# A change to a kernel

A Trainium2 kernel in Tile. Each change is traced through the code before it is run; then its result is given, and at the end why.

## The inputs

From the reference program:

~~~python
D_MODEL = 1024
BATCH = 1
SEQ = 512
DEPTH = 2
DEC_BATCH = 8
DEC_SEQ = 8
PAST_LEN = 2048
PAGE_SIZE = 128
N_META = 16
MIX_WIDTH = D_MODEL
SB_HEADS = 8
SB_WIDTH = MIX_WIDTH // 2
SB_HEAD_DIM = SB_WIDTH // SB_HEADS
SB_BIAS_INIT = -6.0
Q_BLOCK = 128
POOL_WINDOWS = (2, 4, 8, 16)
POOL_GROUPS = len(POOL_WINDOWS)
POOL_WIDTH = MIX_WIDTH // 2
POOL_GROUP_DIM = POOL_WIDTH // POOL_GROUPS
POOL_CTX = max(POOL_WINDOWS) - 1
LRU_WIDTH = D_MODEL
LRU_BLOCKS = 8
LRU_BLOCK_DIM = LRU_WIDTH // LRU_BLOCKS
LRU_CONV = 4
LRU_C = 8.0
FFN_DIM = 2816
FFN_CONV = 3
LN_EPS = 1e-5
DN_ALPHA = (2.0 * DEPTH) ** 0.25
DN_BETA = (8.0 * DEPTH) ** -0.25
N_SB_LAYERS = (DEPTH + 1) // 2
N_LRU_LAYERS = DEPTH // 2
kernel_name = 'hybrid_stickbreak_pool_rglru_convffn_step'
~~~

The reference program's inputs, by name, type and shape:

~~~text
x_prompt: float32 [1, 512, 1024]
x_sample: float32 [8, 8, 1024]
cache_sb_k: float32 [1, 160, 128, 8, 64]
cache_sb_v: float32 [1, 160, 128, 8, 64]
page_table: int32 [8, 16]
state_pool: float32 [1, 8, 15, 512]
state_lru_conv: float32 [1, 8, 3, 1024]
state_lru_h: float32 [1, 8, 1024]
state_ffn_conv: float32 [2, 8, 2, 2816]
meta_tokens: float32 [16, 1024]
sb_w_in: float32 [1, 1024, 2048]
sb_logit_bias: float32 [1, 8]
sb_w_out: float32 [1, 1024, 1024]
pool_w: float32 [1, 4, 128, 128]
pool_scale: float32 [1, 512]
lru_w_in: float32 [1, 1024, 2048]
lru_conv_w: float32 [1, 4, 1024]
lru_conv_b: float32 [1, 1024]
lru_w_a: float32 [1, 8, 128, 128]
lru_b_a: float32 [1, 1024]
lru_w_x: float32 [1, 8, 128, 128]
lru_b_x: float32 [1, 1024]
lru_lambda: float32 [1, 1024]
lru_w_out: float32 [1, 1024, 1024]
ffn_w_up: float32 [2, 1024, 5632]
ffn_conv_w: float32 [2, 3, 2816]
ffn_conv_b: float32 [2, 2816]
ffn_w_down: float32 [2, 2816, 1024]
ln_g: float32 [2, 2, 1024]
ln_b: float32 [2, 2, 1024]
~~~

## The kernel

This version passes the check below. Parts that the changes do not touch are left out, as marked.

~~~python
from contextlib import ExitStack, nullcontext
from collections import deque
from functools import partial
from itertools import chain
import concourse.bass as bass
import concourse.tile as tile
from concourse import mybir
from concourse._compat import with_exitstack
F32 = mybir.dt.float32
F32R = mybir.dt.float32r
BF16 = mybir.dt.bfloat16
I32 = mybir.dt.int32
AF = mybir.ActivationFunctionType
OP = mybir.AluOpType
PSUM = bass.MemoryType.PSUM
D = 1024
KB = 8
NMETA, SEQ = 16, 512
TP = NMETA + SEQ
NS, TS = 8, 8
T = TP + NS * TS
HEADS, HD = 8, 64
PAGE, NPAGES = 128, 16
FFN = 2816
FB = FFN // 128
LGROUPS = ((0, 3), (3, 8))
GROUPS = ((0, 8), (8, 16), (16, 22))
CW = 296
CH = ((0, CW), (CW, T))
SKIP = 14
CH2 = ((SKIP, CW), (CW, T))
ALPHA = 4.0 ** 0.25
EPS = 1e-5
NEG = -1e30
ORDER = ('w0 r0 r1 r2 r3 p0 g0 p1 B01 g1 r4 p2 r5 p3 E01 B23 g2 g3 w1 p4 r6 p5 E23 B45 r7 g4 p6 g5 p7 E45 B67 g6 g7 E67 '
         'o0 o1 o2 o3 o4 o5 o6 o7')
NR = 2
HPS, HPN, HP = 400, 200, 10
KEPT = 3
LAG = 2
STEP = 3.5
HQ, EP = 19, 14
PRO = 6
JOINT = 4
WINDOWS = (2, 4, 8, 16)
CTX = 15
BW = 3 + TP + NS * 11
XW = TP + NS * (1 + TS)
CX = ((0, XW // 2), (XW // 2, XW))
_SM = {}
# ... lines 51 to 55 left out
NSM = _n
_CN = {}
# ... lines 58 to 61 left out
NCN = _n
@with_exitstack
def trunk(ctx: ExitStack, tc: tile.TileContext, I, O):
    nc = tc.nc
    pe, act, dve, pool, sp = nc.tensor, nc.scalar, nc.vector, nc.gpsimd, nc.sync
    con = ctx.enter_context(tc.tile_pool(name="con", bufs=1))
    wp = ctx.enter_context(tc.tile_pool(name="wp", bufs=3))
    xo = ctx.enter_context(tc.tile_pool(name="xo", bufs=8))
    hq = ctx.enter_context(tc.tile_pool(name="hq", bufs=HQ))
    lp = ctx.enter_context(tc.tile_pool(name="lp", bufs=1))
    sm = con.tile([128, NSM], F32, name="sm")
    ident = con.tile([128, 128], F32, name="ident")
    pti = con.tile([1, NS * NPAGES], I32, name="pti")
    nhb = con.tile([128, 10], F32, name="nhb")
    def smc(k, i):
        a = _SM[k][0] + i
        return sm[:, a:a + 1]
    def smr(k):
        return sm[:, _SM[k][0]:_SM[k][1]]
    zero = con.tile([128, 1], F32, name="zero")
    dve.memset(zero, 0.0)
    junk = con.tile([128, 1], F32, name="junk")
    ones = con.tile([128, 128], F32, name="ones")
    dve.memset(ones, 1.0 / D)
    def split(h, l, src, le=None):
        act.activation(h, src, AF.Copy)
        (le or dve).tensor_tensor(l, src, h.bitcast(F32), op=OP.subtract)
    wcfg = {"n": 0, "pools": [(wp, "whl")], "dma": sp}
    def weights(src, nk, le=None, parts=1, between=None):
        raw = wp.tile([128, 1024], F32, tag="wraw", name="wraw", bufs=2)
        wpool, tag = wcfg["pools"][wcfg["n"] % len(wcfg["pools"])]
        wcfg["n"] += 1
        w = wpool.tile([128, 2, 1024], F32R, tag=tag, name="whl")
        step = nk * 128 // parts
        for i in range(parts):
            if len(src.shape) == 3:
                wcfg["dma"].dma_start(raw[:, :nk * 128].rearrange("p (b n) -> p b n", b=src.shape[1]), src)
            else:
                wcfg["dma"].dma_start(raw[:, i * step:i * step + step], src[:, i * step:i * step + step])
        for i in range(parts):
            c = slice(i * step, i * step + step)
            split(w[:, 0, c], w[:, 1, c], raw[:, c], le)
            if between is not None:
                between(i)
        return w
    def mm3(ps, w, xh, xl, lo, hi, nk, k0=0, k1=None):
        n = 3 * k0
        k1 = nk if k1 is None else k1
        for wi, x in ((0, xh), (1, xh), (0, xl)):
            for k in range(k0, k1):
                s = slice(k * 128, (k + 1) * 128)
                pe.matmul(ps, lhsT=w[:, wi, s], rhs=x[k][:, lo:hi],
                          start=(n == 0), stop=(n == 3 * nk - 1))
                n += 1
    def blk(name, dt=F32):
        return hq.tile([128, T], dt, tag="q", name=name)
    def pairA(pfx, i, n=T):
        return (xo.tile([128, XW], F32R, tag="xh", name=f"{pfx}h{i}")[:, :n],
                xo.tile([128, XW], F32R, tag="xl", name=f"{pfx}l{i}")[:, :n])
    def tilesA(pfx):
        t = [pairA(pfx, i) for i in range(KB)]
        return [a for a, _ in t], [b for _, b in t]
    def tilesB(pfx):
        return ([blk(f"{pfx}h{i}", F32R) for i in range(KB)], [blk(f"{pfx}l{i}", F32R) for i in range(KB)])
    rr = {0: [lp.tile([128, CW], F32, name=f"r0_{m}") for m in range(KB)]}
    psum, lpool = {}, {0: lp}
    class Residual:
        def __init__(self, wsrc, nk, ih, il, gain, ln, last=False, chunks=CH, keep=3):
            self.__dict__.update(wsrc=wsrc, nk=nk, ih=ih, il=il, gain=gain, ln=ln, last=last, chunks=chunks, keep=keep)
            self.w = {}
            self.pend = deque()
            self.c, self.rest, self.first, self.s, self.dev = {}, {}, {}, {}, {}
            self.xh = self.xl = None
        def x(self, ci, m):
            lo, hi = self.chunks[ci]
            return rr[ci][m][:, lo - CH[ci][0]:hi - CH[ci][0]]
        def lt(self, ci, tag):
            lo, hi = self.chunks[ci]
            tag += str(ci)
            return lpool[ci].tile([128, CH[ci][1] - CH[ci][0]], F32, tag=tag, name=tag, bufs=2 if tag[:2] == "sq" else 1)[:, :hi - lo]
        def ps(self, ci, name):
            lo, hi = self.chunks[ci]
            return psum["l"](name)[:, :hi - lo]
        def mms(self, ci):
# ... lines 146 to 148 left out
            for n, m in enumerate(range(KB) if ci == 0 else range(KB - 1, -1, -1)):
                w = self.w.pop(m, None)
                if w is None:
                    w = weights(self.wsrc[m], nk)
                if ci == 0 and m >= KB - self.keep:
                    self.w[m] = w
                p = psum["d"]("pr")[:, :hi - lo]
                mm3(p, w, self.ih, self.il, lo, hi, nk, 0, nk // 2)
                yield 0.19 * nk, 0.09 * nk
                mm3(p, w, self.ih, self.il, lo, hi, nk, nk // 2, nk)
                if prev is not None:
                    prev()
                prev = partial(self.post, ci, m, p, n)
                yield 0.19 * nk, 0.09 * nk
            self.finish(ci, prev)
        def both(self, nj):
# ... lines 165 to 167 left out
            seq += [(m, 1) for m in range(KB - 1, nj - 1, -1)]
            late = deque()
            for m, ci in seq:
                lo, hi = self.chunks[ci]
                if m not in ws:
                    ws[m] = weights(self.wsrc[m], nk)
                p = psum["d"]("pr")[:, :hi - lo]
                for k in (0, nk // 2):
                    mm3(p, ws[m], self.ih, self.il, lo, hi, nk, k, nk // 2 if k == 0 else nk)
                    if seen[0] == KB:
                        self.pop(late.popleft())
                if prev is not None:
                    prev()
                prev = partial(self.post, ci, m, p, seen[ci])
                seen[ci] += 1
                if ci:
                    del ws[m]
                if (m, ci) == (KB - 1, 0):
                    late.extend([1, 1, 2, 2] + [1] * (2 * (KB - nj) - 4))
# ... lines 187 to 189 left out
        def finish(self, ci, prev):
            self.pend.append(prev)
            self.pend.append(partial(self.stats, ci))
            for m in range(KB):
                self.pend.append(partial(self.urgent, HPN, self.norm, ci, m))
        def urgent(self, n, f, *args):
            with tc.high_priority(n):
                f(*args)
        def post(self, ci, m, p, n):
            x = self.x(ci, m)
            dve.scalar_tensor_tensor(x, x, self.gain, p, op0=OP.mult, op1=OP.add)
            if n == 0:
                self.c[ci] = [self.lt(ci, t) for t in ("S1", "S2")]
                self.rest[ci] = []
                q = self.ps(ci, "sh")
                pe.matmul(q, lhsT=ones, rhs=x, start=True, stop=True)
                self.s[ci] = q
                if "hold" not in psum:
                    self.s[ci] = self.lt(ci, "s")
                    act.activation(self.s[ci], q, AF.Copy)
            S1, S2 = self.c[ci]
            dve.scalar_tensor_tensor(x, self.s[ci], -float(KB), x, op0=OP.mult, op1=OP.add)
# ... lines 212 to 216 left out
            act.activation(sq, x, AF.Square)
            if self.last and ci == 1 and n >= KB - NR:
                self.rest[ci].append((x, sq))
            else:
                dve.tensor_tensor(S1, self.first.pop(ci, S1), x, op=OP.add)
                pool.tensor_tensor(S2, S2, sq, op=OP.add)
        def stats(self, ci):
            S1, S2 = self.c[ci]
            del self.s[ci]
            mu, q2 = self.ps(ci, "mu"), self.ps(ci, "q2")
            rest = self.rest[ci]
            for p, S, k in ((mu, S1, 0), (q2, S2, 1)):
                for i, r in enumerate([S] + [x[k] for x in rest]):
                    pe.matmul(p, lhsT=ones, rhs=r, start=i == 0, stop=i == len(rest))
            self.c[ci] = mu, q2
            self.urgent(HPS, self.deviation, ci, S1, S2)
        def deviation(self, ci, S1, S2):
            mu, q2 = self.c[ci]
            act.activation(S1, mu, AF.Square)
            act.activation(junk, mu[:, :1], AF.Abs_reciprocal_sqrt, scale=0.0, bias=ones[:, :1])
            self.dev[ci] = dve.scalar_tensor_tensor(S2, q2, EPS, S1, op0=OP.add, op1=OP.subtract)
            act.activation(S1, S2, AF.Abs_reciprocal_sqrt)
            t = self.lt(ci, "sq")
            dve.scalar_tensor_tensor(t, S1, -0.5, S1, op0=OP.mult, op1=OP.mult)
            dve.tensor_tensor(t, t, S2, op=OP.mult)
            dve.scalar_tensor_tensor(q2, t, 1.5, S1, op0=OP.add, op1=OP.mult)
            if not self.last and self.xh is None:
                self.xh, self.xl = tilesB("x")
        def norm(self, ci, m):
            lo, hi = self.chunks[ci]
            mu, rs = self.c[ci]
            x = self.x(ci, m)
            g, b = smc("lng", self.ln * 8 + m), smc("lnb", self.ln * 8 + m)
            with tc.issue_after(self.dev[ci].ins):
                dve.tensor_tensor(x, x, mu, op=OP.subtract)
            dve.scalar_tensor_tensor(x, x, g, rs, op0=OP.mult, op1=OP.mult)
            act.activation(x, x, AF.Identity, bias=b)
            if self.last:
                sp.dma_start(O["y"][:, m, lo - SKIP:hi - SKIP], x)
            else:
                h = self.xh[m][:, lo:hi]
                act.activation(h, x, AF.Copy)
                pool.tensor_tensor(self.xl[m][:, lo:hi], x, h.bitcast(F32), op=OP.subtract)
        def pop(self, n=1):
            for _ in range(n):
                if self.pend:
                    self.pend.popleft()()
        def second(self):
            for k, _ in enumerate(self.mms(1)):
                if k == 0:
                    self.pop()
                elif k >= 2:
                    self.pop(1 if k < 12 else 2)
    with ExitStack() as c1:
        kvp = c1.enter_context(tc.tile_pool(name="kvp", bufs=3))
        p1 = c1.enter_context(tc.tile_pool(name="p1", bufs=1))
        tp = c1.enter_context(tc.tile_pool(name="tp", bufs=7))
        ps = c1.enter_context(tc.tile_pool(name="ps1", bufs=1, space=PSUM))
        def pst(tag, name):
            return ps.tile([128, 512], F32, tag=tag, name=name, bufs={"d": 2, "z": 2, "t": 2}.get(tag, 1))
        psum["d"] = partial(pst, "d")
        psum["l"] = partial(pst, "z")
        def tmp(name, dt=F32, n=T):
            return hq.tile([128, n], dt, tag="q", name=name)
        def small(name):
            return tp.tile([128, 257], F32, tag="s", name=name)
        xh, xl = tilesA("x")
        def load_x():
            lo, hi = CH[0]
            for i in range(KB):
                sp.dma_start(rr[0][i], I["xT"][:, i, lo:hi])
                split(xh[i][:, lo:hi], xl[i][:, lo:hi], rr[0][i])
        raw = wp.tile([128, 1024], F32, tag="wraw", name="wraw", bufs=2)
        w0 = wp.tile([128, 2, 1024], F32R, tag="whl", name="whl")
        xr = []
        for i in range(KB):
            if i % 2 == 0:
                sp.dma_start(raw[:, i * 128:i * 128 + 256], I["w_qk"][0][:, i * 128:i * 128 + 256])
            xr.append(tmp(f"xr{i}", n=T - CW))
            sp.dma_start(xr[i], I["xT"][:, i, CH[1][0]:])
        for i in range(KB):
            if i % 2 == 0:
                c = slice(i * 128, i * 128 + 256)
                split(w0[:, 0, c], w0[:, 1, c], raw[:, c])
            split(xh[i][:, CH[1][0]:], xl[i][:, CH[1][0]:], xr[i])
        wqk = [w0, weights(I["w_qk"][1], KB)]
        load_x()
# ... lines 304 to 309 left out
        cn = p1.tile([128, 66], F32, name="cn")
        sp.dma_start(cn, I["const"][:, _CN["inv"][0]:])
        mk = tmp("mk")
        sp.dma_start(mk[:, :464], I["const"][:, 128:592])
        mb = p1.tile([128, 128 + 464], BF16, name="mb")
# ... lines 315 to 320 left out
        def qk(m, ch, w):
            lo, hi = CH[ch]
            p = pst("d", "pqk")[:, :hi - lo]
            for k in (0, 4):
                mm3(p, w, xh, xl, lo, hi, KB, k, k + 4)
                if k == 0:
                    yield 1.5, 0.73
            if m < 4:
                act.activation(qT[m][:, lo:hi], p, AF.Copy)
            else:
                act.activation(kT[m - 4][:, lo:hi], p, AF.Copy)
                if ch == 0:
                    sp.dma_start(O["kT"][:, m - 4, :], kT[m - 4])
            yield 1.5, 0.73
        order = [(0, 1)]
        for m in range(1, KB):
# ... lines 337 to 345 left out
        for b in range(2):
            t = p1.tile([128, 4, 4, 32], F32, name=f"qb{b}")
# ... lines 348 to 354 left out
        qt = p1.tile([128, 4, 32], F32, name="qt")
# ... lines 356 to 360 left out
        qz = [[p1.tile([128, 128], F32, name=f"qz{h2}_{i}") for i in range(2)] for h2 in range(2)]
        for h2 in range(2):
            for t in qz[h2]:
                pool.memset(t[64 - h2 * 64:128 - h2 * 64, :], 0.0)
        ots = p1.tile([128, 4, 80], F32, name="ots")
        st = {}
        def weigh(z, n, bias, nbias, carry, new):
            sg = new("sg")
            kp = new("kp")
            act.activation(sg[:, :n], z[:, :n], AF.Sigmoid, bias=bias, scale=0.125)
            act.activation(kp[:, :n], z[:, :n], AF.Sigmoid, bias=nbias, scale=-0.125)
            dve.tensor_tensor_scan(kp[:, n - 1::-1], kp[:, n - 1::-1], zero.to_broadcast([128, n]),
                                   1.0 if carry is None else carry, op0=OP.mult, op1=OP.add)
            if carry is None:
                dve.tensor_tensor(sg[:, :n - 1], sg[:, :n - 1], kp[:, 1:n], op=OP.mult)
            else:
                pool.tensor_copy(kp[:, n:n + 1], carry)
                dve.tensor_tensor(sg[:, :n], sg[:, :n], kp[:, 1:n + 1], op=OP.mult)
            return sg, kp[:, 0:1]
        def g_v():
            v.extend(hq.tile([128, 512], F32, tag="q", name=f"v{i}") for i in range(5))
            for half in range(2):
                w = [weights(I["w_v"][2 * half + i], KB) for i in range(2)]
                for i in range(5):
                    n = 128 if i < 4 else T - SEQ
                    p = pst("d", "pv")[:n, :256]
                    j = 0
                    for k in range(KB):
                        s = slice((k % 4) * 256, (k % 4 + 1) * 256)
                        for x, wi in ((xh, 0), (xl, 0), (xh, 1)):
                            pe.matmul(p, lhsT=x[k][:, i * 128:i * 128 + n], rhs=w[k // 4][:, wi, s],
                                      start=(j == 0), stop=(j == 3 * KB - 1))
                            j += 1
                    act.activation(v[i][:n, half * 256:(half + 1) * 256], p, AF.Copy)
                    if half == 1:
                        sp.dma_start(O["v"][i * 128:i * 128 + n, :], v[i][:n, :])
                    yield 2.6, 0.6
            st["v"] = True
        def g_qk():
            for m in range(KB - KEPT, KB):
                yield from qk(m, 0, wqk[m])
        def g_pool():
            pout = p1.tile([128, 4, 1 + NS, CTX], F32, name="pout")
            sp.dma_start(pout[:, :, 1:, :], I["st_pool"])
            dd = {}
            for g in (3, 2, 1, 0):
                w = weights(I["w_u"][g], KB)
                if g == 0:
                    wpl = weights(I["w_pool"], 4)
                W = WINDOWS[g]
                ue = [tmp(f"ue{g}"), small(f"us{g}")]
                nP = CTX + TP
                nS = NS * (CTX + TS)
                pool.memset(ue[0][:, :CTX], 0.0)
                us = ue[1][:, :nS].rearrange("p (s n) -> p s n", s=NS)
                pool.tensor_copy(us[:, :, :CTX], pout[:, g, 1:, :])
                for lo, hi in CH:
                    p = pst("d", "pu")[:, :hi - lo]
                    mm3(p, w, xh, xl, lo, hi, KB, 0, 4)
                    yield 1.5, 0.73
                    mm3(p, w, xh, xl, lo, hi, KB, 4, 8)
                    e = min(hi, TP)
                    act.activation(ue[0][:, CTX + lo:CTX + e], p[:, :e - lo], AF.Copy)
                    if hi > TP:
                        act.activation(us[:, :, CTX:], p[:, TP - lo:].rearrange("p (s n) -> p s n", s=NS), AF.Copy)
                    yield 1.5, 0.73
                pool.tensor_copy(pout[:, g, 0, :], ue[0][:, nP - CTX:nP])
                pool.tensor_copy(pout[:, g, 1:, :], us[:, :, TS:])
                d = ue[0]
                for part, n in ((0, nP), (1, nS)):
                    s = ue[part]
                    step = 1
                    while step < W:
                        s2 = (small if part else tmp)(f"s{g}_{part}_{step}")
                        dve.tensor_tensor(s2[:, step * 2 - 1:n], s[:, step * 2 - 1:n], s[:, step - 1:n - step],
                                          op=OP.add)
                        s = s2
                        step *= 2
                    if part == 0:
                        m = small(f"pm{g}")
                        dve.tensor_tensor(m[:, :16], s[:, CTX:CTX + 16], cn[:, g * 16:g * 16 + 16], op=OP.mult)
                        dve.tensor_tensor(m[:, :16], m[:, :16], ue[0][:, CTX:CTX + 16], op=OP.subtract)
                        dve.scalar_tensor_tensor(d[:, CTX:n], s[:, CTX:n], 1.0 / W, ue[0][:, CTX:n],
                                                 op0=OP.mult, op1=OP.subtract)
                        dve.tensor_copy(d[:, CTX:CTX + 16], m[:, :16])
                    else:
                        sv = s[:, :n].rearrange("p (s n) -> p s n", s=NS)[:, :, CTX:]
                        ds = p1.tile([128, NS * TS], F32, name=f"ds{g}")
                        dve.scalar_tensor_tensor(ds.rearrange("p (s n) -> p s n", s=NS), sv, 1.0 / W,
                                                 us[:, :, CTX:], op0=OP.mult, op1=OP.subtract)
                dd[g] = d, ds
            sp.dma_start(O["pool"], pout)
            oh, ol = st["o"] = tilesA("o")
            def parts(g):
                d, ds = dd[g]
                dh, dl = tmp(f"dh{g}", F32R), tmp(f"dl{g}", F32R)
                split(dh[:, :TP], dl[:, :TP], d[:, CTX:CTX + TP])
                split(dh[:, TP:], dl[:, TP:], ds)
                return g, dh, dl
            nxt = parts(3)
            for g in (2, 1, 0, None):
                g0, dh, dl = nxt
                if g is not None:
                    nxt = parts(g)
                yield 0.0
                for lo, hi in CH:
                    p = pst("d", "pp")[:, :hi - lo]
                    j = 0
                    for wi, x in ((0, dh), (0, dl), (1, dh)):
                        pe.matmul(p, lhsT=wpl[:, wi, g0 * 128:g0 * 128 + 128], rhs=x[:, lo:hi],
                                  start=(j == 0), stop=(j == 2))
                        j += 1
                    sc = smc("psc", g0)
                    act.activation(oh[4 + g0][:, lo:hi], p, AF.Copy, scale=sc)
                    dve.scalar_tensor_tensor(ol[4 + g0][:, lo:hi], p, sc, oh[4 + g0][:, lo:hi].bitcast(F32),
                                             op0=OP.mult, op1=OP.subtract)
                yield 0.8
        def g_prompt():
            oh, ol = st["o"]
            acc, zq, aq = {}, deque(), deque()
            def zs(c, i, h2):
                h, n = 2 * c + h2, 128 * (i + 1)
                rows = slice(h2 * 64, h2 * 64 + 64)
                q = qz[h2][i % 2]
                pool.tensor_copy(q[rows, :], qT[c][rows, i * 128:n])
                z = pst("z", "zp")
                pe.matmul(z[:, :n], lhsT=q, rhs=kT[c][:, :n], start=True, stop=False)
                pe.matmul(z[:, i * 128:n], lhsT=idb, rhs=cmb, start=False, stop=True)
                return weigh(z, n, smc("hb", h), nhb[:, h:h + 1], None, tmp)[0]
            def tr(c, i, h2, a):
                n = 128 * (i + 1)
                t = pst("t", "tpp")
                for k in range(i + 1):
                    pe.transpose(t[:, k * 128:k * 128 + 128], a[:, k * 128:k * 128 + 128], ident)
                A = p1.tile([128, 512], F32, tag="at", name=f"at{c}_{i}_{h2}", bufs=4)
                act.activation(A[:, :n], t[:, :n], AF.Copy)
                return A
            def av(c, i, at):
                if i == 0:
                    acc[c] = pst("op", "op")
                o, n = acc[c], 128 * (i + 1)
                for k in range(i + 1):
                    for h2 in range(2):
                        h = 2 * c + h2
                        pe.matmul(o[h2 * 64:h2 * 64 + 64, i * 128:n], lhsT=v[k][:, h * 64:h * 64 + 64],
                                  rhs=at[h2][:, k * 128:k * 128 + 128], start=(k == 0), stop=(k == i))
                if i == 3:
                    split(oh[c][:, :SEQ], ol[c][:, :SEQ], o)
            steps = [(c, i, h2) for c in range(4) for i in range(4) for h2 in range(2)]
            for s in steps + [None] * (LAG + 3):
                if s is not None:
                    zq.append((s, zs(*s)))
                    yield 0.25 * (s[1] + 1)
                if len(zq) > LAG or (s is None and zq):
                    (c, i, h2), a = zq.popleft()
                    aq.append(((c, i), tr(c, i, h2, a)))
                    yield 0.12 * (i + 1)
                if len(aq) > 2 or (s is None and len(aq) > 1):
                    at = [aq.popleft(), aq.popleft()]
                    av(*at[0][0], [x[1] for x in at])
                    yield 0.3 * (at[0][0][1] + 1)
        def g_tail():
            z = pst("z", "zt")
            z2 = pst("z", "zt2")
            for c in range(4):
                pe.matmul(z[c * 32:c * 32 + 32, :], lhsT=qt[:, c, :], rhs=kT[c][:, :512], start=True, stop=True)
            for c in range(4):
                pe.matmul(z2[c * 32:c * 32 + 32, :16], lhsT=qt[:, c, :], rhs=kT[c][:, 512:TP],
                          start=True, stop=False)
            pe.matmul(z2[:, :16], lhsT=idb, rhs=tmb, start=False, stop=True)
            tb, tnb = smc("hbr", 1), nhb[:, 9:10]
            a2, carry = weigh(z2, 16, tb, tnb, None, small)
            a1, _ = weigh(z, 512, tb, tnb, carry, tmp)
            yield 0.6
            t = pst("t", "tt")
            for k in range(4):
                pe.transpose(t[:, k * 128:k * 128 + 128], a1[:, k * 128:k * 128 + 128], ident)
            an1 = tmp("an1")
            act.activation(an1[:, :512], t, AF.Copy)
            t = pst("t", "tt")
            pe.transpose(t[:16, :128], a2[:, :16], ident)
            an2 = small("an2")
            act.activation(an2[:16, :128], t[:16, :128], AF.Copy)
            yield 1.5, 0.73
            o = pst("op", "op")
            for k in range(5):
                for c in range(4):
                    l = an1[:, k * 128 + c * 32:k * 128 + c * 32 + 32] if k < 4 else an2[:16, c * 32:c * 32 + 32]
                    vv = v[k] if k < 4 else v[4][:16]
                    pe.matmul(o[c * 32:c * 32 + 32, :128], lhsT=l, rhs=vv[:, c * 128:c * 128 + 128],
                              start=(k == 0), stop=(k == 4))
            ot = small("ot")
            act.activation(ot[:, :128], o[:, :128], AF.Copy)
            t = pst("t", "tt")
            pe.transpose(t[:, :128], ot[:, :128], ident)
            tv = t[:, :128].rearrange("p (c h q) -> p c h q", c=4, h=2)
            for h2 in range(2):
                rows = slice(h2 * 64, h2 * 64 + 64)
                dve.tensor_copy(ots[rows, :, :16], tv[rows, :, h2, :])
            yield 2.0
        def g_out():
            st["res"] = Residual(I["w_o"], KB, *st["o"], ALPHA, 0, keep=2)
            yield from st["res"].mms(0)
        def g_sample():
            hp = partial(tc.high_priority, HP)
            sb, snb = smc("hbr", 0), nhb[:, 8:9]
            last = NPAGES // 2 - 1
            units = [(r, u) for r in range(4) for u in [None] + list(range(last, -1, -1))]
            paged = [x for x in units if x[1] is not None]
            carry, acc, kts, vts, an0 = {}, {}, {}, {}, {}
            page = {}
            def load(src, tiles, n):
# ... lines 573 to 575 left out
                t = tiles[r, u] = kvp.tile([128, 2, 2, 512], F32, tag=src, name=src)
                for b in range(2):
                    for j in range(2):
                        g = (2 * r + b) * NPAGES + 2 * u + j
                        if g not in page:
                            page[g] = nc.values_load(
                                pti[0:1, g:g + 1], engines=(mybir.EngineType.SP,), min_val=0,
                                max_val=I["ck"].shape[0] - 1,
                                skip_runtime_bounds_check_because="page ids index the pool")
                        pg = page[g] if src == "ck" else page.pop(g)
                        sp.dma_start(t[:, b, j, :], I[src][bass.ds(pg, 1)].rearrange("o p n -> (o p) n"))
            def logits(r, u):
                z = pst("z", "zs")
                if u is None:
                    for b in range(2):
                        for c in range(4):
                            pe.matmul(z[c * 32:c * 32 + 32, :80], lhsT=qb[b][:, c, r, :], rhs=kT[c][:, SEQ:T],
                                      start=(b == 0), stop=False)
                    pe.matmul(z[:, :80], lhsT=idb, rhs=smb[:, r * 80:r * 80 + 80], start=False, stop=True)
                    return z, 80
                kt = kts.pop((r, u))
                for b in range(2):
                    for c in range(4):
                        pe.matmul(z[c * 32:c * 32 + 32, :256].rearrange("p (j n) -> p j n", j=2),
                                  lhsT=qb[b][:, c, r, :], rhs=kt[:, b, :, c * 128:c * 128 + 128],
                                  start=(b == 0), stop=(b == 1))
                return z, 256
            def soften(r, z, n):
                a, carry[r] = weigh(z, n, sb, snb, carry.get(r), small)
                return a
            def transp(r, u, a):
                t = pst("t", "ts")
                an = small("an0" if u is None else "an")
                if u is None:
                    an0[r] = an
                    pe.transpose(t[:80, :128], a[:, :80], ident)
                    act.activation(an[:80, :128], t[:80, :128], AF.Copy)
                else:
                    for j in range(2):
                        pe.transpose(t[:, j * 128:j * 128 + 128], a[:, j * 128:j * 128 + 128], ident)
                    act.activation(an[:, :256], t[:, :256], AF.Copy)
                return an
            def weighted(r, u, an):
                if u == last:
                    acc[r] = pst("os", "av").rearrange("p (b n) -> p b n", b=2)[:, :, :128]
                av, vt = acc[r], vts.pop((r, u))
                for j in range(2):
                    for c in range(4):
                        pe.matmul(av[c * 32:c * 32 + 32], lhsT=an[:, j * 128 + c * 32:j * 128 + c * 32 + 32],
                                  rhs=vt[:, :, j, c * 128:c * 128 + 128],
                                  start=(u == last and j == 0), stop=False, skip_group_check=True)
                if u == 0:
                    for c in range(4):
                        for b in range(2):
                            pe.matmul(av[c * 32:c * 32 + 32, b, :], lhsT=an0[r][:80, c * 32:c * 32 + 32],
                                      rhs=v[4][:80, c * 128:c * 128 + 128], start=False, stop=(b == 1),
                                      skip_group_check=True)
# ... lines 633 to 637 left out
            def finish(r, os_):
                t = pst("t", "ts")
                pe.transpose(t[:, :128], os_[:, 128:256], ident)
                tv = t[:, :128].rearrange("p (c b h q) -> p c b h q", c=4, b=2, h=2)
                for h2 in range(2):
                    rows = slice(h2 * 64, h2 * 64 + 64)
                    dve.tensor_copy(ots[rows, :, 16 + r * 16:32 + r * 16].rearrange("p c (b q) -> p c b q", b=2),
                                    tv[rows, :, :, h2, :])
            for n in range(2):
                load("ck", kts, n)
            load("cv", vts, 0)
            a, an, done = None, None, None
            nk, nv, clk = 2, 1, 0.0
            for k in range(-1, len(units) + 1):
                cur = units[k] if 0 <= k < len(units) else None
                nxt = units[k + 1] if k + 1 < len(units) else None
                prev = units[k - 1] if k >= 1 else None
                if prev is not None and prev[1] == 0:
                    while "v" not in st:
                        clk -= spend(next(fill))
                fin = None
                if nxt is not None:
                    if nxt[1] is not None:
                        load("ck", kts, nk)
                        load("cv", vts, nv)
                        nk, nv = nk + 1, nv + 1
                    with hp():
                        z = logits(*nxt)
                if prev is not None and prev[1] is not None:
                    with hp():
                        fin = weighted(*prev, an)
                with hp():
                    an_ = transp(*cur, a) if cur is not None else None
                    if nxt is not None:
                        a = soften(nxt[0], *z)
                    if done is not None:
                        finish(*done)
                an, done = an_, fin
                clk += STEP
                while clk > 0.0:
                    f = next(fill, None)
                    if f is None:
                        break
                    clk -= spend(f)
            finish(*done) if done is not None else None
        def spend(f):
            return f[0] if isinstance(f, tuple) else f
        fill = chain(g_qk(), g_v(), g_pool(), g_prompt(), g_tail(), g_out())
        with tc.manual_schedule(engines={mybir.EngineType.PE}):
            g_sample()
            for _ in fill:
                pass
        oh, ol = st["o"]
        for c in range(4):
            split(oh[c][:, SEQ:], ol[c][:, SEQ:], ots[:, c, :])
        res = st["res"]
    rp = ctx.enter_context(tc.tile_pool(name="rp", bufs=1))
    lpool[1] = rp
    ps = ctx.enter_context(tc.tile_pool(name="ps2", bufs=1, space=PSUM))
    w2 = ctx.enter_context(tc.tile_pool(name="w2", bufs=3))
    ep = ctx.enter_context(tc.tile_pool(name="ep", bufs=EP))
    wcfg.update(pools=[(wp, "whl"), (w2, "w2")], dma=sp)
    def pd(name, n=512):
        return ps.tile([128, 512], F32, tag="d", name=name, bufs=4)[:, :n]
    psum["d"] = pd
    psum["l"] = lambda name: ps.tile([128, 512], F32, tag="l", name=name, bufs=4)
    psum["hold"] = True
    def et(name, dt=F32, n=BW):
        return ep.tile([128, n], dt, tag="e", name=name)
    rr[1] = [rp.tile([128, T - CW], F32, name=f"r1_{m}") for m in range(KB)]
    for m in range(KB):
        sp.dma_start(rr[1][m], I["xT"][:, m, CH[1][0]:])
    def evac_ext(e, p, lo, hi, k):
        z = min(hi, TP)
        act.activation(e[:, k + lo:k + z], p[:, :z - lo], AF.Copy)
        if hi > TP:
            ev = e[:, k + TP:k + TP + NS * (k + TS)].rearrange("p (s n) -> p s n", s=NS)
            act.activation(ev[:, :, k:], p[:, TP - lo:].rearrange("p (s n) -> p s n", s=NS), AF.Copy)
    def ext_view(e, k):
        return e[:, k + TP:k + TP + NS * (k + TS)].rearrange("p (s n) -> p s n", s=NS)
    def ffn(L, res, last):
        xh, xl = res.xh, res.xl
        chunks = res.chunks
        skip = chunks[0][0]
        fst = rp.tile([128, FB, NS, 2], F32, tag="fst", name=f"fst{L}")
        sp.dma_start(fst, I["st_ffn"][L])
        fout = rp.tile([128, FB, 1 + NS, 2], F32, tag="fout", name=f"fout{L}")
        es, ts = {}, {}
        def g_chunk(j, w, ci):
            lo, hi = chunks[ci]
            p = pd("pg", hi - lo)
            mm3(p, w, xh, xl, lo, hi, KB, 0, 4)
            yield
            mm3(p, w, xh, xl, lo, hi, KB, 4, 8)
            if ci == 0:
                e = es[j] = et(f"ge{j}")
                pool.memset(e[:, :2 + skip], 0.0)
                pool.tensor_copy(ext_view(e, 2)[:, :, :2], fst[:, j])
            evac_ext(es[j], p, lo, hi, 2)
            yield
        def conv(j):
            e = es.pop(j)
            ev = ext_view(e, 2)
            pool.tensor_copy(fout[:, j, 0, :], e[:, TP:TP + 2])
# ... lines 742 to 745 left out
            t = ts[j] = et(f"gc{j}")
            dve.tensor_scalar(t[:, :n], e[:, :n], cws[0], smc("fcb", L * FB + j), op0=OP.mult, op1=OP.add)
            dve.scalar_tensor_tensor(t[:, :n], e[:, 1:n + 1], cws[1], t[:, :n], op0=OP.mult, op1=OP.add)
            dve.scalar_tensor_tensor(t[:, :n], e[:, 2:n + 2], cws[2], t[:, :n], op0=OP.mult, op1=OP.add)
            act.activation(t[:, :n], t[:, :n], AF.Gelu_apprx_tanh)
        def val(j):
            t = ts.pop(j)
            tv = t[:, 2 + TP:2 + TP + NS * (TS + 2)].rearrange("p (s n) -> p s n", s=NS)[:, :, :TS]
            wv = weights(I["w_vv"][L, j], KB)
# ... lines 755 to 763 left out
            h, l = pairA("f", j)
            split(h[:, skip:], l[:, skip:], f[:, skip:], pool)
            return h, l
        ws = {}
        n = 0
        for j in range(PRO):
            ws[j] = weights(I["w_g"][L, j], KB, pool)
            for _ in g_chunk(j, ws[j], 0):
                if n == 0:
                    res.pop()
                elif n >= 2:
                    res.pop(2)
                n += 1
        res.pop(99)
        for j in range(PRO):
            for _ in g_chunk(j, ws[j], 1):
                pass
            conv(j)
        for gi, (a, b) in enumerate(GROUPS):
# ... lines 783 to 793 left out
            if gi < len(GROUPS) - 1:
                for m in range(KB):
                    w = weights(I[f"w_d{gi}"][L, m], nk)
                    for ci, (lo, hi) in enumerate(chunks):
                        p = pd("pdn", hi - lo)
                        mm3(p, w, hh, hl, lo, hi, nk)
                        x = rr[ci][m][:, lo - CH[ci][0]:]
                        dve.scalar_tensor_tensor(x, x, ALPHA if gi == 0 else 1.0, p, op0=OP.mult, op1=OP.add)
            else:
# ... lines 803 to 808 left out
    lst = rp.tile([128, KB, NS, 3], F32, tag="fst", name="lst")
    sp.dma_start(lst, I["st_conv"])
    lco = rp.tile([128, KB, 1 + NS, 3], F32, name="lco")
    lho = rp.tile([128, KB, 1 + NS], F32, name="lho")
    lm = smr("lam")
    sc4 = con.tile([128, KB], F32, name="sc4")
    w1 = con.tile([128, 4, KB], F32, name="w1")
    dve.tensor_scalar(w1[:, 0], lm, -1.0, None, op0=OP.mult)
    dve.tensor_tensor(w1[:, 1], lm, w1[:, 0], op=OP.max)
    act.activation(w1[:, 1], w1[:, 1], AF.Sigmoid, scale=-1.0)
    dve.tensor_scalar(w1[:, 2], w1[:, 1], -1.0, 2.0, op0=OP.mult, op1=OP.add)
    dve.reciprocal(w1[:, 2], w1[:, 2])
# ... lines 821 to 830 left out
    sc8 = con.tile([128, KB], F32, name="sc8")
    dve.tensor_scalar(sc8, w1[:, 0], -16.0, None, op0=OP.mult)
    xh, xl = res.xh, res.xl
    es, gts, xcs, hss = {}, {}, {}, {}
    ys, wgas, rgs, igs = {}, {}, {}, {}
    def rec_c(i, w, ci):
        lo, hi = CH[ci]
        p = pd("prc", hi - lo)
        mm3(p, w, xh, xl, lo, hi, KB, 0, 4)
        yield
        mm3(p, w, xh, xl, lo, hi, KB, 4, 8)
        if ci == 0:
            e = es[i] = et(f"re{i}")
            pool.memset(e[:, :3], 0.0)
            pool.tensor_copy(ext_view(e, 3)[:, :, :3], lst[:, i])
        evac_ext(es[i], p, lo, hi, 3)
        yield
    def gate_c(i, w, ci):
        lo, hi = CH[ci]
        p = pd("pgt", hi - lo)
        mm3(p, w, xh, xl, lo, hi, KB, 0, 4)
        yield
        mm3(p, w, xh, xl, lo, hi, KB, 4, 8)
        if ci == 0:
            gts[i] = blk(f"gt{i}")
        act.activation(gts[i][:, lo:hi], p, AF.Copy)
        yield
    def conv4(i):
        e = es.pop(i)
        ev = ext_view(e, 3)
        pool.tensor_copy(lco[:, i, 0, :], e[:, TP:TP + 3])
        pool.tensor_copy(lco[:, i, 1:, :], ev[:, :, TS:])
        n = TP + NS * (TS + 3)
        cws = [smc("lcw", k * 8 + i) for k in range(4)]
        t = et(f"rt{i}")
        act.activation(t[:, :n], e[:, :n], AF.Identity, scale=cws[0], bias=smc("lcb", i))
        dve.scalar_tensor_tensor(t[:, :n], e[:, 1:n + 1], cws[1], t[:, :n], op0=OP.mult, op1=OP.add)
        dve.scalar_tensor_tensor(t[:, :n], e[:, 2:n + 2], cws[2], t[:, :n], op0=OP.mult, op1=OP.add)
# ... lines 869 to 874 left out
        dve.tensor_copy(ch, xc)
        pool.tensor_tensor(cl, xc, ch.bitcast(F32), op=OP.subtract)
        xcs[i] = xc, ch, cl
    def starts(t):
        return t[:, TP:XW].rearrange("p (s n) -> p s n", s=NS)[:, :, 0:1]
    def tokens(t):
        return t[:, TP:XW].rearrange("p (s n) -> p s n", s=NS)[:, :, 1:]
    order = {}
    def after(key):
        return tc.issue_after(order[key].ins) if key in order else nullcontext()
    def gates(i):
# ... lines 886 to 888 left out
        with after("sqrt"):
            for k, (dst, bn) in enumerate(((rgs[i], "lba"), (igs[i], "lbx"))):
                for lo, hi in CX:
                    p = psum["l"]("pga")[:, :hi - lo]
                    j = 0
                    for wi, x in ((0, ch), (1, ch), (0, cl)):
                        pe.matmul(p, lhsT=wga[:, wi, c0 + k * 128:c0 + k * 128 + 128], rhs=x[:, lo:hi],
                                  start=(j == 0), stop=(j == 2))
                        j += 1
                    order["sig"] = act.activation(dst[:, lo:hi], p, AF.Sigmoid, bias=smc(bn, i))
    def lru(ids):
        ws = {}
        with after("sig"), after("gelu"):
            for i in ids:
                w = ws[i] = et(f"aa{i}", n=XW)
                act.activation(w, rgs[i], AF.Exp, scale=sc8[:, i:i + 1])
            for i in ids:
                order["tanh"] = act.activation(rgs[i], rgs[i], AF.Tanh, scale=sc4[:, i:i + 1])
        for i in ids:
            w, rg, ig = ws[i], rgs.pop(i), igs.pop(i)
            xc = xcs.pop(i)[0]
            pool.tensor_tensor(ig, ig, xc, op=OP.mult)
            t = et(f"nt{i}", n=XW)
# ... lines 912 to 925 left out
    def gelu(ids):
        with after("sig"):
            for i in ids:
                order["gelu"] = act.activation(gts[i], gts[i], AF.Gelu_apprx_tanh)
    def fin(i):
        hs, y = hss.pop(i), gts.pop(i)
        dve.tensor_tensor(y[:, :TP], y[:, :TP], hs[:, :TP], op=OP.mult)
        yv = y[:, TP:].rearrange("p (s n) -> p s n", s=NS)
        dve.tensor_tensor(yv, yv, tokens(hs), op=OP.mult)
        h, l = ys[i] = pairA("y", i)
        dve.tensor_copy(h, y)
        pool.tensor_tensor(l, y, h.bitcast(F32), op=OP.subtract)
    seq = [("r", 0), ("r", 1), ("r", 2), ("r", 3), ("g", 0)]
    ws = {}
    n = 0
    for k, i in seq:
        w = ws[k, i] = weights(I["w_rec" if k == "r" else "w_gate"][i], KB, pool)
        for _ in (rec_c if k == "r" else gate_c)(i, w, 0):
            if n == 0:
                res.pop()
            elif n >= 2:
                res.pop(2)
# ... lines 948 to 995 left out
_OUTS = {"y": (128, KB, T - SKIP), "kT": (128, 4, T), "v": (T, 512), "pool": (128, 4, 1 + NS, CTX),
# ... lines 997 to 1000 left out
    def put(k, a):
        lo, hi = _CN[k]
        c[:, lo:hi] = a.reshape(128, hi - lo)
# ... lines 1004 to 1016 left out
def _pack(inp):
    import numpy as np
    A = {k: np.asarray(a) for k, a in inp.items()}
    ac = np.ascontiguousarray
    out = {}
    def feat(a):
        f = a.shape[-1] // 128
        return np.moveaxis(a.reshape(a.shape[:-1] + (f, 128)), -1, 0)
    def wblk(w):
        k, m = w.shape
        return ac(w.reshape(k // 128, 128, m // 128, 128).transpose(2, 1, 0, 3).reshape(m // 128, 128, k))
# ... lines 1028 to 1054 left out
    def put(k, a):
        lo, hi = _SM[k]
        sm[:, lo:hi] = a.reshape(128, hi - lo)
# ... lines 1058 to 1077 left out
    def tok(a):
        a = np.moveaxis(a, (1, 0), (-2, -1))
        return a.reshape(a.shape[:-2] + (-1,))
# ... lines 1081 to 1088 left out
def kernel(**inputs):
    import concourse.bacc as _bacc
    from concourse.bass_utils import run_bass_kernel_spmd as _run
    arrays = _pack(inputs)
    nc = _bacc.Bacc("TRN2", target_bir_lowering=False, num_devices=1)
    ins = {k: nc.dram_tensor("in_" + k, a.shape, mybir.dt.from_np(a.dtype), kind="ExternalInput").ap()
           for k, a in arrays.items()}
    outs = {k: nc.dram_tensor("out_" + k, s, F32, kind="ExternalOutput").ap() for k, s in _OUTS.items()}
    with tile.TileContext(nc, schedule_with_timeline_sim=True) as tc:
        trunk(tc, ins, outs)
    r = _run(nc, [{"in_" + k: a for k, a in arrays.items()}], core_ids=[0])
    return _unpack({k: r.results[0]["out_" + k] for k in _OUTS})
~~~

## The check

Each version is built for the chip and then run in the instruction-level simulator with its race detector on. The run must end, and the outputs must be finite and agree with the reference within bounds. A version can fail by a data race, a semaphore race, a deadlock, NaN or inf, wrong values, a read of memory that it has not written, or a refusal by the build. The simulator fills memory that was never written with NaN and refuses most reads of bytes that still belong to an earlier tile. Tile gives a tile its slot at its first write; tiles of one tag take their slots in the order in which the code first writes them, while other ready work may be reordered; a deadlock over slots is found when the kernel is built.

## Change 1, to the kernel above

~~~diff
--- before.py
+++ after.py
@@ -403,9 +403,28 @@
             pout = p1.tile([128, 4, 1 + NS, CTX], F32, name="pout")
             sp.dma_start(pout[:, :, 1:, :], I["st_pool"])
             dd = {}
+            oh, ol = st["o"] = tilesA("o")
+            def mixed(g):
+                d, ds = dd.pop(g)
+                dh, dl = tmp(f"dh{g}", F32R), tmp(f"dl{g}", F32R)
+                split(dh[:, :TP], dl[:, :TP], d[:, CTX:CTX + TP])
+                split(dh[:, TP:], dl[:, TP:], ds)
+                yield 0.0
+                for lo, hi in CH:
+                    p = pst("d", "pp")[:, :hi - lo]
+                    j = 0
+                    for wi, x in ((0, dh), (1, dh), (0, dl)):
+                        pe.matmul(p, lhsT=wpl[:, wi, g * 128:g * 128 + 128], rhs=x[:, lo:hi],
+                                  start=(j == 0), stop=(j == 2))
+                        j += 1
+                    sc = smc("psc", g)
+                    act.activation(oh[4 + g][:, lo:hi], p, AF.Copy, scale=sc)
+                    dve.scalar_tensor_tensor(ol[4 + g][:, lo:hi], p, sc, oh[4 + g][:, lo:hi].bitcast(F32),
+                                             op0=OP.mult, op1=OP.subtract)
+                yield 0.8
             for g in (3, 2, 1, 0):
                 w = weights(I["w_u"][g], KB)
-                if g == 0:
+                if g == 2:
                     wpl = weights(I["w_pool"], 4)
                 W = WINDOWS[g]
                 ue = [tmp(f"ue{g}"), small(f"us{g}")]
@@ -449,32 +468,12 @@
                         dve.scalar_tensor_tensor(ds.rearrange("p (s n) -> p s n", s=NS), sv, 1.0 / W,
                                                  us[:, :, CTX:], op0=OP.mult, op1=OP.subtract)
                 dd[g] = d, ds
+                if g < 2:
+                    yield from mixed(g + 2)
             sp.dma_start(O["pool"], pout)
-            oh, ol = st["o"] = tilesA("o")
-            def parts(g):
-                d, ds = dd[g]
-                dh, dl = tmp(f"dh{g}", F32R), tmp(f"dl{g}", F32R)
-                split(dh[:, :TP], dl[:, :TP], d[:, CTX:CTX + TP])
-                split(dh[:, TP:], dl[:, TP:], ds)
-                return g, dh, dl
-            nxt = parts(3)
-            for g in (2, 1, 0, None):
-                g0, dh, dl = nxt
-                if g is not None:
-                    nxt = parts(g)
-                yield 0.0
-                for lo, hi in CH:
-                    p = pst("d", "pp")[:, :hi - lo]
-                    j = 0
-                    for wi, x in ((0, dh), (0, dl), (1, dh)):
-                        pe.matmul(p, lhsT=wpl[:, wi, g0 * 128:g0 * 128 + 128], rhs=x[:, lo:hi],
-                                  start=(j == 0), stop=(j == 2))
-                        j += 1
-                    sc = smc("psc", g0)
-                    act.activation(oh[4 + g0][:, lo:hi], p, AF.Copy, scale=sc)
-                    dve.scalar_tensor_tensor(ol[4 + g0][:, lo:hi], p, sc, oh[4 + g0][:, lo:hi].bitcast(F32),
-                                             op0=OP.mult, op1=OP.subtract)
-                yield 0.8
+            yield from mixed(1)
+            st["mix"] = mixed(0)
+            next(st["mix"])
         def g_prompt():
             oh, ol = st["o"]
             acc, zq, aq = {}, deque(), deque()
@@ -511,6 +510,11 @@
                 if s is not None:
                     zq.append((s, zs(*s)))
                     yield 0.25 * (s[1] + 1)
+                if s == steps[1]:
+                    yield from st["mix"]
+                if s is None and "tail" not in st:
+                    st["tail"] = g_tail()
+                    yield next(st["tail"])
                 if len(zq) > LAG or (s is None and zq):
                     (c, i, h2), a = zq.popleft()
                     aq.append(((c, i), tr(c, i, h2, a)))
@@ -682,7 +686,7 @@
             finish(*done) if done is not None else None
         def spend(f):
             return f[0] if isinstance(f, tuple) else f
-        fill = chain(g_qk(), g_v(), g_pool(), g_prompt(), g_tail(), g_out())
+        fill = chain(g_qk(), g_v(), g_pool(), g_prompt(), (f for f in iter(lambda: next(st["tail"], None), None)), g_out())
         with tc.manual_schedule(engines={mybir.EngineType.PE}):
             g_sample()
             for _ in fill:
~~~

### Trace

1. The hunks, in order.
- Hunk 1a: `tilesA("o")` moves to the head of `g_pool`; new generator `mixed(g)` joins the old `parts` and the mixing matmuls. It touches tags "xh", "xl" (pool `xo`, bufs=8), "q" (`dh`, `dl`), PSUM tag "d", and reorders the three terms to (0,dh),(1,dh),(0,dl).
- Hunk 1b: `wpl = weights(I["w_pool"], 4)` moves from g == 0 to g == 2; tags "wraw" (bufs=2) and "whl" (pool `wp`, bufs=3).
- Hunk 2: `mixed(g + 2)` runs at the end of the trips g = 1 and g = 0; the old tail loop is replaced by `mixed(1)` and the first segment of `mixed(0)`.
- Hunk 3: in `g_prompt`, the rest of `mixed(0)` runs after `steps[1]`; the first segment of `g_tail` runs at the first `None` step (PSUM tag "z", `small`, `tmp`).
- Hunk 4: `fill` drains `st["tail"]` in place of `g_tail()`.

2. Which group is mixed when? The loop is `for g in (3, 2, 1, 0)` and the call is `if g < 2: yield from mixed(g + 2)`.
- g = 3: no call. g = 2: no call.
- g = 1: `mixed(3)`; `dd[3]` was set on the first trip. It writes `oh[7]`, `ol[7]`.
- g = 0: `mixed(2)`; writes `oh[6]`, `ol[6]`.
- After the loop: `mixed(1)` writes index 5, `mixed(0)` index 4.
Every `dd.pop(g)` finds its key, and `wpl` is bound at g = 2, before the closure first reads it at g = 1. All four groups are mixed once.

3. Does the new term order change the value? The three products are wh·dh, wl·dh, wh·dl, the same set as before. `start=(j == 0)` stays on the first matmul, which covers all of `p` (128 partitions × 296 columns, 1184 bytes, inside one bank). Only the rounding order of the fp32 sum moves.

4. How many "xh" tiles exist, and in how many slots? `xo = tc.tile_pool(name="xo", bufs=8)`. `pairA` allocates `tag="xh"` and `tag="xl"` whatever the prefix. `xh, xl = tilesA("x")` makes eight of each; their first writes are `split(xh[i][:, CH[1][0]:], ...)` for i = 0..7, at the start of the kernel. All eight slots of each tag are taken from then on. The call `tilesA("o")` takes no slot, because a slot is given at the first write, so moving that line up costs nothing by itself. What counts is the position of the first write of an "o" tile.

5. When does an input tile free its slot? Its release depends on all its accessors. The last readers of `xh`, `xl` in the printed code are in `g_pool`: `mm3(p, w, xh, xl, lo, hi, KB, 0, 4)` reads k = 0..3 and `mm3(..., 4, 8)` reads k = 4..7, for both chunks, on every trip, g = 0 included. `g_out` reads `st["o"]`, not `xh`. So no "xh" or "xl" slot comes free before the g = 0 matmuls of chunk `CH[1]` have run. In the passing version the first "o" write, `oh[7]`, is traced after the whole loop, so every such read precedes it.

6. Where is the first "o" write now? `mixed(3)` runs at the end of g = 1. `act.activation(oh[7][:, 0:296], p, AF.Copy, scale=sc)` needs a ninth "xh" slot while the g = 0 reads of all eight input tiles are still untraced. That write must hold until a g = 0 matmul of chunk 1 is done. Can the g = 0 matmuls run ahead of it? The work is traced under `tc.manual_schedule(engines={mybir.EngineType.PE})`; the test below uses tile slots only.

7. PSUM tag "d" has `bufs` 2 (`{"d": 2, "z": 2, "t": 2}`), and tiles of one tag are first written in code order. The sequence around this point:
- "pu" g = 1, chunk 0 and chunk 1: evacuated into `ue[0]`, `us`; both slots come free.
- "pp" g = 3, chunk (0, 296): slot A. Its readers are the `oh[7]` activation and the `ol[7]` `scalar_tensor_tensor`.
- "pp" g = 3, chunk (296, 592): slot B. Same two readers, columns 296..592.
- "pu" g = 0, chunk 0: the third tile; it needs A or B released.
A and B are released only after their readers run. The readers need an "xh" and an "xl" slot. Those slots need the g = 0 matmuls, whose first write needs A or B. The cycle is: `oh[7]` write → release of an input `xh[k]` → `mm3` of g = 0 into "pu" → free "d" slot → release of "pp" → `oh[7]` write. Reordering of other ready work cannot break it, since "pu" g = 0 may not be first written ahead of the two "pp" tiles of its tag. No other printed generator frees a slot here: `g_sample` uses "z", "t", "os" and does not read `xh`. This is a deadlock over slots on every schedule.

8. Tag "whl", three slots, briefly. Order: w_u[3], w_u[2], `wpl`, w_u[1], w_u[0], then w_o blocks in `g_out`. w_u[1] takes the slot of w_u[3], w_u[0] that of w_u[2]; `wpl` keeps the third until `mixed(0)` ends in `g_prompt`, which precedes `g_out`. Three slots suffice.

9. `mixed(0)` resumed in `g_prompt`. `next(st["mix"])` traces the two splits and stops at `yield 0.0`. At s = (0, 0, 1) the matmuls and the writes of `oh[4]`, `ol[4]` follow; `steps[1]` occurs once. The first write of `oh[0]` comes later, in `av` at i == 3. `dh0`, `dl0` hold two "q" slots across two steps, against HQ = 19; a full count of live "q" tiles needs the omitted lines and is not formed.

10. The early tail. With LAG = 2 there are five `None` steps; the first starts `g_tail`. Its `z` and `z2` take both "z" slots; the last prompt `zp` tiles have their only readers, the two Sigmoids, already traced in `weigh`, so those slots drain. `a1` ("q") and `a2` ("s", bufs=7) stay live until the transposes after `g_prompt` ends. `pst("op", "op")` of the tail is still traced after the last `av` and its split. `qt` is written in omitted lines, not guessed at.

11. The new `fill` member. The generator expression calls `next(st["tail"], None)` lazily, after `g_prompt` is exhausted and the key exists. It yields `(1.5, 0.73)` and `2.0`, then meets the sentinel; `spend` accepts both forms.

12. Weighing. Steps 2, 3, 8 and 11 close; steps 9 and 10 add some pressure on "q" and "s" that is at most a possible fault and lies later in the trace. Step 7 is certain: eight "xh" slots, a ninth tile written before the last reads of the eight, and both "d" slots pinned by that write. It rests on printed lines and is met when the kernel is built, before any data moves. The forecast is a deadlock over slots.

Verdict before the run: it deadlocks (chance of passing: 3 in 100).

### Result

The version deadlocked.

~~~text
DeadlockException: Deadlock detected!
Tile pu_2078 (needed by I-2079, InstMatmult from kernel.py::113) is waiting for a slot of tag 'd' of pool 'ps1' (bufs=2); all of that tag's slots are held by pp_2057, pp_2063.
Tile oh7_1482 (needed by I-2061, InstActivation from kernel.py::421) is waiting for a slot of tag 'xh' of pool 'xo' (bufs=8); all of that tag's slots are held by xh0_99, xh1_101, xh2_103, xh3_105, xh4_107, xh5_109, xh6_111, xh7_113.
Tile wraw_3842 (needed by I-3844, InstDMACopy from kernel.py::100) is waiting for a slot of tag 'wraw' (without tag= or offset=, a tile's tag is its name) of pool 'wp' (bufs=2); all of that tag's slots are held by wraw_3665, wraw_3755.
Tile cv_2121 (needed by I-2122, InstDMACopy from kernel.py::590) is waiting for a slot of tag 'cv' (without tag= or offset=, a tile's tag is its name) of pool 'kvp' (bufs=3); all of that tag's slots are held by cv_1801, cv_1922, cv_2000.
Tile whl_3666 (needed by I-3668, InstActivation from kernel.py::87) is waiting for a slot of tag 'whl' (without tag= or offset=, a tile's tag is its name) of pool 'wp' (bufs=3); all of that tag's slots are held by whl_1685, whl_2070, whl_3585.
If the tiles on a line above must be live at the same time, raise bufs= for their tag or give some of them another tag.
  line 1101, in kernel: with tile.TileContext(nc, schedule_with_timeline_sim=True) as tc:
~~~

## Trying a fix

Steps 5 to 7 found this fault: `pu_2078` waits for a tag "d" slot held by `pp_2057` and `pp_2063`, while `oh7_1482` waits for one of the eight "xh" slots held by `xh0_99` to `xh7_113`. A repair must trace both `mm3` chunks of g = 0 before the first "o" write.

~~~diff
--- before.py
+++ after.py
@@ -444,4 +444,6 @@
                         act.activation(us[:, :, CTX:], p[:, TP - lo:].rearrange("p (s n) -> p s n", s=NS), AF.Copy)
                     yield 1.5, 0.73
+                if g == 0:
+                    yield from mixed(3)
                 pool.tensor_copy(pout[:, g, 0, :], ue[0][:, nP - CTX:nP])
                 pool.tensor_copy(pout[:, g, 1:, :], us[:, :, TS:])
@@ -469,6 +471,6 @@
                                                  us[:, :, CTX:], op0=OP.mult, op1=OP.subtract)
                 dd[g] = d, ds
-                if g < 2:
-                    yield from mixed(g + 2)
+                if g == 0:
+                    yield from mixed(2)
             sp.dma_start(O["pool"], pout)
             yield from mixed(1)
~~~

`mixed(3)` now follows the last reads of `xh` and `xl`, so the input slots can drain before `oh[7]` and the "pp" tiles depend on no later "pu". Only one `dh`, `dl` pair is live, where the passing version traced two. The remaining risk is tag "s": `us` of g = 0 and later the early tail's `a2` are held across more sample steps, against seven slots. The live tiles appear to fit, so a pass is likely. Chance of passing: 84 in 100.

The patched version passed the check.

The pass confirms that the deadlock is cured with the early tail and the reordered terms kept. The patched version was not run on a chip. It gives up mixing group 3 before the g = 0 matmuls; `mixed(3)` and `mixed(2)` stay inside that trip. Tracing both after the loop would also break this cycle. The cause's "must" is too strong: enough further "xh" and "xl" slots, if space allowed, would also break the cycle. Neither hunk was tested alone.

## Why change 1 failed

The rule comes from the code and the message: a tile cannot take a slot that only later work, itself blocked by that tile, can release. In the original kernel the mixing lines stood after the whole `for g in (3, 2, 1, 0)` loop, so every read of the input tiles was traced before the first "o" write. That position protected them.

On a chip. The build stops while the instructions are being ordered, so no program exists and nothing reaches a chip.

The trace in hindsight. Step 7 decided it, built on steps 4 and 5 and on the place of the first "o" write in step 6. The `manual_schedule` named in step 6 did not matter.

The patched version leaves the early `wpl` of step 8, the resumed `mixed(0)` of step 9, the early tail of step 10 and the new `fill` member of step 11 as the change wrote them. Its pass shows that they build and run correctly there, the reordered terms of step 3 included. The "q" count of step 9 was still not formed, and the pass shows only that the slots suffice in the patched version.

To carry over. When a write is moved earlier and its tile shares a full tag with inputs that are still to be read, find the last reader of those inputs. Then check whether that reader waits, directly or through other work, for the moved write. Here it waited for a PSUM slot that the moved write kept pinned, but a slot of any tag or another dependency closes the same cycle.
